# Two-layer hybrid network: RWKV recurrence, gated linear attention and conditioned normalisation

A Trainium2 kernel in Tile, and a series of changes to it. Each change is traced through the code, then its result is given.

The kernel records every engine operation in its own `Scheduler`, which reorders ready work by cost and then emits it through Tile. For each layer it forms modulation vectors, normalises the input into high and low fp32r halves, and projects them with streamed weights split the same way by `weights`. `rwkv_proj` leaves its results for each pair of heads in DRAM tiles, `rwkv_quad` runs the chunked recurrence on two pairs at a time, and `rwkv_end` normalises and gates the output. In `layer`, generators are advanced in turn: `order` mixes projection trips and fill work, and `rstep` advances the recurrence once `cnt` shows enough trips. Dependences follow the recorded order, and small pools with a few slots per tag bound the tiles that are live.

## The inputs

The reference program's inputs, by name, type and shape:

~~~text
x_prompt: float32 [1, 128, 2048]
x_sample: float32 [1, 512, 2048]
state_gla: float32 [1, 2, 2, 6, 64, 128]
state_rwkv: float32 [1, 2, 2, 12, 64, 64]
c: float32 [1, 2048]
c_ctx: float32 [2048]
w_mod: float32 [2, 2048, 6144]
b_mod: float32 [2, 6144]
norm_w: float32 [2, 2048]
w_in: float32 [2, 2048, 7056]
w_out: float32 [2, 2048, 2048]
gla_a2: float32 [2, 2, 16, 384]
gla_a_bias: float32 [2, 2, 384]
gla_norm_w: float32 [2, 768]
cm_norm_w: float32 [2, 512]
cm_ws: float32 [2, 4, 128, 128]
cm_bs: float32 [2, 4, 128]
rw_w0: float32 [2, 2, 768]
rw_w2: float32 [2, 2, 64, 768]
rw_a0: float32 [2, 2, 768]
rw_a2: float32 [2, 2, 64, 768]
rw_kk: float32 [2, 768]
rw_ka: float32 [2, 768]
rw_rk: float32 [2, 12, 64]
rw_gn_w: float32 [2, 768]
final_norm_w: float32 [2048]
~~~

## The kernel

This version passes the check below. Parts that the changes do not touch are left out, as marked.

~~~python
from contextlib import ExitStack, contextmanager, nullcontext
import concourse.bass as bass
import concourse.tile as tile
from concourse import mybir
from concourse._compat import with_exitstack
F32 = mybir.dt.float32
F32R = mybir.dt.float32r
AF = mybir.ActivationFunctionType
ALU = mybir.AluOpType
AX = mybir.AxisListType
PSUM = bass.MemoryType.PSUM
DRAM = bass.MemoryType.DRAM
D = 2048
KT = 16
NT = 640
HALF = 320
CTX = 128
DEPTH = 2
KAPPA = 0.60653065971263342
LN2 = 0.69314718055994531
C_GQ, C_GK, C_GV, C_GG, C_GL = 0, 384, 768, 1536, 2304
C_CU, C_CV, C_CG = 2320, 2832, 3344
C_RR, C_RK, C_RV, C_RG, C_RL = 3856, 4624, 5392, 6160, 6928
K_ID, K_BO, K_SEL, K_MF, K_MB, K_MK = 0, 128, 256, 258, 386, 514
K_SC, K_SG = 642, 967
K_END = 1287
BOOST = 100000
RSTEP = 1
GANG = True
NRAW, NHI, NLO, N6 = 5,3,3,6
TABW = 0
NPM = 2
PLAN = (0, 10, 10)
HOLD = 1.5
BURST = 0.8
LINGER = 0.15
SLK = 0.3
BV = 0.9
OB = 0
SLD = 0.5
# ... lines 41 to 43 left out
NMD = 1
PB = 0.3
def _mask(dims):
    m = 1
    for s, n in dims:
        if s == 0 or n == 1:
            continue
        if s == 1 and m == 1:
            m = (1 << n) - 1
            continue
        r, have = m, 1
        while have < n:
            t = min(have, n - have)
            r |= r << (s * t) if t == have else (r << (s * t))
            have += t
# ... lines 59 to 63 left out
class Scheduler:
    SEM = {"PE": 0.055, "ACT": 0.034, "DVE": 0.034, "POOL": 0.078, "SP": 0.026}
    RUNS = ((4, 0.009), (64, 0.011), (128, 0.013), (256, 0.018), (512, 0.027), (1024, 0.046), (2048, 0.084), (4096, 0.159))
    WINDOW, SHARE = 3.41333, 0.36
    def __init__(self, tc):
        nc = tc.nc
        self.tc = tc
        self.real = {"PE": nc.tensor, "ACT": nc.scalar, "DVE": nc.vector, "POOL": nc.gpsimd, "SP": nc.sync}
        self.ops, self.W, self.R = [], {}, {}
        self.tag, self.caps, self.psum, self.dram = {}, {}, set(), set()
        self.users, self.seen, self.head = {}, {}, {}
        self.mc = {}
        self.boost = 0
        self.gang = None
    @contextmanager
    def together(self):
        keep, self.gang = self.gang, [] if self.gang is None else self.gang
        yield
        self.gang = keep
    def engine(self, e):
        return _Engine(self, e)
    def pool(self, ctx, name, bufs, space=None):
        p = ctx.enter_context(self.tc.tile_pool(name=name, bufs=bufs, **({"space": space} if space else {})))
        return _Pool(self, p, name, bufs, space)
# ... lines 88 to 176 left out
    def either(self, *forms):
        _, e, fn, kw = forms[0]
        o = self.rec(e.e, fn, (), kw)
        wr = [kw["out"]]
        rd = [a for k, a in kw.items() if k != "out" and hasattr(a, "tensor")]
        alts = []
        for bias, f, n, k in forms:
            x = _Op()
            self.price(x, f.e, n, wr, rd, k)
            alts.append((bias, f.e, n, k, x.cost, x.tail, x.lock, x.tab))
        o.alts = alts
    def price(self, o, eng, fn, wr, rd, kw):
        def free(a):
            r = 1
            for s in a.shape[1:]:
                r *= int(s)
            return r
        o.mode, o.work, o.lock, o.tab = "full", 0.0, False, None
        if eng == "PE":
# ... lines 196 to 200 left out
            K, M, N = int(l.shape[0]), free(l), free(r)
# ... lines 202 to 268 left out
    def run(self):
# ... lines 270 to 299 left out
        def free_at(e, lock):
            return max(t[e], locked["POOL" if e == "DVE" else "DVE"]) if lock else t[e]
# ... lines 302 to 319 left out
        def take(a, k):
            i = a[k][1]
            a[k] = a[-1]
            a.pop()
            heapq.heapify(a)
            return i
        def choose_pe(a, s):
            if mode != "full":
                k = min(range(len(a)), key=lambda j: (ops[a[j][1]].mode != mode, ops[a[j][1]].mode == "full", a[j][0]))
                return take(a, k)
            big = [j for j in range(len(a)) if ops[a[j][1]].mode == "full"]
            if big and len(big) < len(a):
                small = [ops[x[1]] for x in a if ops[x[1]].mode != "full"]
                if s - min(o.ready for o in small) < HOLD and sum(sum(p.cost for p in o.gang) if o.gang else o.cost for o in small) < BURST:
                    return take(a, min(big, key=lambda j: a[j][0]))
                return take(a, min((j for j in range(len(a)) if ops[a[j][1]].mode != "full"), key=lambda j: a[j][0]))
            return heapq.heappop(a)[1]
# ... lines 337 to 339 left out
        while True:
# ... lines 341 to 367 left out
            for n, o in enumerate(o.gang or [o]):
# ... lines 369 to 409 left out
                for m in o.tiles:
                    left[m] -= 1
                    rel[m] = max(rel.get(m, 0.0), o.end + 0.05)
                    if left[m] == 0 and self.tag[m] is not None:
                        g = self.tag[m]
                        slots[g].append(rel[m])
                        admit(g)
        assert len(order) == len(ops), {g: len(w) for g, w in wait.items() if w}
        self.t, self.busy, self.sw, self.order = t, busy, sw, order
        for o in order:
            getattr(self.real[o.eng], o.fn)(*o.args, **o.kw)
class _Engine:
    def __init__(self, s, e):
        self.s, self.e = s, e
    def __getattr__(self, fn):
        return lambda *a, **k: self.s.rec(self.e, fn, a, k)
class _Pool:
    def __init__(self, s, p, name, bufs, space):
        self.s, self.p, self.name, self.bufs, self.space = s, p, name, bufs, space
    def tile(self, shape, dt, tag=None, name=None):
        k = {"tag": tag} if tag is not None else {}
        t = self.p.tile(shape, dt, name=name, **k)
        n = t.tensor.name
        g = None
        if self.bufs > 1 or tag is not None:
            g = (self.name, tag if tag is not None else name)
            self.s.caps[g] = self.bufs
        self.s.tag[n] = g
        if self.space == PSUM:
            self.s.psum.add(n)
        elif self.space == DRAM:
            self.s.dram.add(n)
        return t
@with_exitstack
def tile_hybrid(ctx: ExitStack, tc: tile.TileContext, I, O, layers=DEPTH, pairs=6, gpairs=3, cms=4, dbg=None):
    nc = tc.nc
    sch = Scheduler(tc)
    V, S, G, T, Q = [sch.engine(e) for e in ("DVE", "ACT", "POOL", "PE", "SP")]
    def mm(out, lhsT, rhs, start=True, stop=True):
        T.matmul(out=out, lhsT=lhsT, rhs=rhs, start=start, stop=stop, skip_group_check=True)
    together = sch.together if GANG else nullcontext
    def pool(n, b, space=None):
        return sch.pool(ctx, n, b, space)
    cst = pool("cst", 1)
    hp = pool("hp", KT)
    wraw = pool("wraw", NRAW)
    whi = pool("whi", NHI)
    wlo = pool("wlo", NLO)
    t640 = pool("t640", N6)
    t320 = pool("t320", 2)
    tss = pool("tss", 1)
    tset = pool("tset", 2)
    tbk = pool("tbk", 1)
    tmg = pool("tmg", 1)
    tgb = pool("tgb", 1)
    ts2 = pool("ts2", 1)
    ts3 = pool("ts3", NA2)
    tsm = pool("tsm", 7)
    tmod = pool("tmod", NMD)
    twin = pool("twin", 2)
    tw3 = pool("tw3", NW3)
    pz = pool("pz", 3, space=PSUM)
    pm = pool("pm", NPM, space=PSUM)
    pl = pool("pl", 5 - NPM, space=PSUM)
    dr = pool("dr", 1, space=DRAM)
    drr = pool("drr", 3, space=DRAM)
    drp = pool("drp", 6, space=DRAM)
    def T6():
        return t640.tile([128, NT], F32, tag="t", name="t640")
    def T3():
        return t320.tile([128, 320], F32, tag="t", name="t320")
    def W3():
        return tw3.tile([128, 325], F32, tag="t", name="tw3")
    def PM():
        return pm.tile([128, 512], F32, tag="m", name="pm")
    def PZ():
        return pz.tile([128, 512], F32, tag="z", name="pz")
    def PL():
        return pl.tile([128, 512], F32, tag="l", name="pl")
    def TS():
        return tsm.tile([128, 64], F32, tag="s", name="tsm")
    kc = cst.tile([128, K_SG], F32, name="kc")
    Q.dma_start(out=kc[:, 0:K_MF], in_=I["k_pack"][:, 0:K_MF])
    ident = kc[:, K_ID:K_ID + 128]
    bones = kc[:, K_BO:K_BO + 128]
    scanm = kc[:, K_SC:K_SC + 325]
    lnb = cst.tile([128, 2], F32, name="lnb")
    V.memset(lnb[:, 0:1], 1.0)
    V.memset(lnb[:, 1:2], 10.0 * LN2)
    ta = [cst.tile([128, NT], F32R, name=f"ta{r}") for r in range(2)]
    pv = [cst.tile([128, 128], F32, name=f"pv{l}") for l in range(layers)]
    pd = [cst.tile([128, 48], F32, name=f"pd{l}") for l in range(layers)]
    csp = cst.tile([128, KT, 32], F32, name="csp")
    modt = [cst.tile([128, 48, 2], F32, name=f"modt{l}") for l in range(layers)]
    amul = cst.tile([128, KT, 2], F32, name="amul")
    scar = [[cst.tile([128, 64], F32, name=f"scar{j}{d}") for d in range(2)] for j in range(2)]
    xr_d = dr.tile([NT, D], F32, name="xr_d")
    gate_d = [dr.tile([2, D], F32, name=f"gate_d{l}") for l in range(layers)]
    od = [[dr.tile([128, NT], F32, name=f"od{l}_{k}") for k in range(KT)] for l in range(layers)]
    lk = cst.tile([128, 32, 32], F32, name="lk")
    def tables():
        Q.dma_start(out=kc[:, K_MF:K_SG], in_=I["k_pack"][:, K_MF:K_SG])
        G.memset(lk, 0.0)
    def rows_to_columns(dst, parts):
        rows = T6()
        r0 = 0
        for ap in parts:
            for a, c0 in (ap if isinstance(ap, list) else [(ap, 0)]):
                n, w = a.shape
                Q.dma_start(out=rows[r0:r0 + n, c0:c0 + w], in_=a)
            r0 += n
        ps = PM()
        T.transpose(out=ps[:, 0:r0], in_=rows[0:r0, 0:128], identity=ident[0:r0, 0:r0])
        V.tensor_copy(out=dst, in_=ps[:, 0:r0])
    def params_norm(l):
        rows_to_columns(pv[l][:, 0:64], [I[n][l].rearrange("(r c) -> r c", c=128) for n in ("norm_w", "b_mod")])
# ... lines 526 to 537 left out
    def cond():
        cr = T6()
        Q.dma_start(out=cr[0:16, 0:128], in_=I["c_ctx"].rearrange("(r c) -> r c", c=128))
        Q.dma_start(out=cr[16:32, 0:128], in_=I["c"].rearrange("b (r c) -> (b r) c", c=128))
        ps = PM()
        T.transpose(out=ps[:, 0:32], in_=cr[0:32, 0:128], identity=ident[0:32, 0:32])
        cs = TS()
        V.tensor_copy(out=cs[:, 0:32], in_=ps[:, 0:32])
        th = TS()
        S.activation(out=th[:, 0:32], in_=cs[:, 0:32], func=AF.Tanh, scale=0.5)
        V.scalar_tensor_tensor(out=th[:, 0:32], in0=th[:, 0:32], scalar=1.0, in1=cs[:, 0:32], op0=ALU.add, op1=ALU.mult)
        V.memset(csp, 0.0)
        for b in range(2):
            V.tensor_scalar(out=csp[:, :, b], in0=th[:, 16 * b:16 * b + 16], scalar1=0.5, scalar2=None, op0=ALU.mult)
    def mod_pieces(ps, l, g, ks, first, last, big=False):
        for k in ks[::2]:
            if big:
                raw = mod_place(8 * g + k // 2).rearrange("p (j n) -> p j n", j=2)
            else:
                raw = wraw.tile([128, 4, 128], F32, tag="raw", name="raw").rearrange("p j n -> p (j n)").rearrange("p (j n) -> p j n", j=2)
            Q.dma_start(out=raw, in_=I["w_mod"][l, k * 128:(k + 2) * 128, g * 256:(g + 1) * 256].rearrange("(k p) n -> p k n", p=128))
            for i in range(2):
                j = (k + i) % 4
                sch.boost += BOOST if big else 0
                mm(ps[32 * j:32 * j + 32, 0:256], csp[:, k + i, :], raw[:, i, :], start=first, stop=last)
                sch.boost -= BOOST if big else 0
    def mod_end(l, g, sb, bcol, ps):
        for b in range(2):
            mm(ps[:, 2 * b:2 * b + 2], sb[:, 128 * b:128 * b + 128], kc[:, K_SEL:K_SEL + 2], start=(b == 0))
        V.tensor_tensor(out=modt[l][:, 2 * g:2 * g + 2, :], in0=ps[:, 0:4].rearrange("p (j c) -> p j c", c=2),
                        in1=bcol[:, 2 * g:2 * g + 2].unsqueeze(2).to_broadcast([128, 2, 2]), op=ALU.add)
    mplace = [0]
    def mod_place(n):
        m = mplace[0]
        mplace[0] += 1
        if m < RAW0 or m % 3 == 0:
            return hp.tile([128, NT], F32, tag="hi", name="mraw")[:, 0:512]
        m = (m - m // 3) % 28
        if m < 26:
            return xpart(m)
        return twin.tile([128, 3, HALF], F32, tag="w", name="xw").rearrange("p a t -> p (a t)")[:, 0:512]
    def mod_group(l, g, bcol):
        ps = PM()
        for n, ks in enumerate(P4):
            mod_pieces(ps, l, g, ks, n == 0, n == 3, True)
        sb = tmod.tile([128, 256], F32, tag="md", name="md")
        V.tensor_copy(out=sb, in_=ps[:, 0:256])
        mod_end(l, g, sb, bcol, PM())
    def mod_slow(l, groups, bcol):
        for g in groups:
            sb = tmod.tile([128, 256], F32, tag="md", name="md")
            for n, ks in enumerate(P4):
                ps = PM()
                mod_pieces(ps, l, g, ks, True, True)
                if n == 0:
                    V.tensor_copy(out=sb, in_=ps[:, 0:256])
                else:
                    V.tensor_tensor(out=sb, in0=sb, in1=ps[:, 0:256], op=ALU.add)
                yield
            mod_end(l, g, sb, bcol, PM())
    XSETS = (((tgb, "gb"), 5), ((tmg, "svu"), 5), ((tset, "ag"), 5), ((tset, "ag"), 5), ((tset, "ken"), 2), ((tset, "ken"), 2), ((tss, "ss"), 2))
    xset = [None]
    def xpart(n):
        for (p, t), k in XSETS:
            if n < k:
                break
            n -= k
        if n == 0:
            xset[0] = p.tile([128, {5: 2560, 2: 1280}[k]], F32, tag=t, name="x" + t)
        return xset[0][:, 512 * n:512 * n + 512]
    def x_tile(g, i):
        return xpart(XORD.index((g, i)))
    XORD = [(g, i) for g in (0, 1) for i in range(5)] + [(g, i) for i in range(5) for g in (2, 3)]
    def x_src(l, g, i):
        if l:
            src = xr_d[128 * i:128 * i + 128]
        else:
            src = I["x_prompt"][0] if i == 0 else I["x_sample"][0, 128 * i - 128:128 * i]
        return src[:, 512 * g:512 * g + 512]
    def rows_rstd(ssum, r, i0, i1):
        v = TS()
        V.tensor_reduce(out=v[:, i0:i1], in_=ssum[:, 4 * i0:4 * i1].rearrange("p (i g) -> p i g", g=4), axis=AX.X, op=ALU.add)
        rstd(r[:, i0:i1], v[:, i0:i1], 1.0 / D, 1e-6, (v[:, 8 + i0:8 + i1], v[:, 16 + i0:16 + i1]))
    def diagonals(r, i0, i1):
        t = lk.rearrange("p s t -> p (s t)")
        for i in range(i0, i1):
            V.tensor_scalar(out=t[:, 128 * i:128 * i + 128], in0=ident, scalar1=r[:, i:i + 1], scalar2=None, op0=ALU.mult)
        return [t[:, 128 * i:128 * i + 128] for i in range(i0, i1)]
    def turned(ys, dg, ks, ps0, ps1):
        c = ps0()
        for j, k in enumerate(ks):
# ... lines 629 to 642 left out
    def load_x():
# ... lines 644 to 651 left out
        for ks in P4:
# ... lines 653 to 657 left out
            for k, c, x in turned(ys, None, ks, PM, PL):
                xt = h[k] = hp.tile([128, NT], F32, tag="lo", name="lo")
# ... lines 660 to 662 left out
    def rstd(dst, src_ps, mul, eps, t=None):
        v = dst if t is None else t[0]
        V.tensor_scalar(out=v, in0=src_ps, scalar1=mul, scalar2=eps, op0=ALU.mult, op1=ALU.add)
        S.activation(out=dst, in_=v, func=AF.Sqrt)
        V.reciprocal(out=dst, in_=dst)
        if t is not None:
            u = t[1]
            V.tensor_tensor(out=u, in0=dst, in1=dst, op=ALU.mult)
            V.tensor_tensor(out=u, in0=u, in1=v, op=ALU.mult)
            V.tensor_scalar(out=u, in0=u, scalar1=-0.5, scalar2=1.5, op0=ALU.mult, op1=ALU.add)
            V.tensor_tensor(out=dst, in0=dst, in1=u, op=ALU.mult)
    SEG = ((0, 0, CTX), (1, CTX, NT))
    def halves(hi, lo, x, bv=BV):
        sch.either((0.0, S, "activation", dict(out=hi, in_=x, func=AF.Copy)), (bv, V, "tensor_copy", dict(out=hi, in_=x)))
        sub = dict(out=lo, in0=x, in1=hi.bitcast(F32), op=ALU.subtract)
        V.tensor_tensor(**sub)
    def split(x, k):
        hi = hp.tile([128, NT], F32R, tag="hi", name="hi")
        lo = hp.tile([128, NT], F32R, tag="lo", name="lo")
        halves(hi, lo, x)
        return hi, lo
    def h_prep(l, ks, src):
        k0, k1 = ks[0], ks[-1] + 1
        V.scalar_tensor_tensor(
            out=amul[:, k0:k1], in0=modt[l][:, 16 + k0:16 + k1, :], scalar=1.0,
            in1=pv[l][:, k0:k1].unsqueeze(2).to_broadcast([128, k1 - k0, 2]), op0=ALU.add, op1=ALU.mult)
        for k, c, x in src:
            y = T6()
            S.activation(out=y[:, 0:CTX], in_=c, func=AF.Identity, scale=amul[:, k, 0:1], bias=modt[l][:, k, 0:1])
            V.tensor_scalar(out=y[:, CTX:NT], in0=x, scalar1=amul[:, k, 1:2], scalar2=modt[l][:, k, 1:2], op0=ALU.mult, op1=ALU.add)
            yield k, split(y, k)
    side = []
    P4 = [[0, 1, 2, 3], [4, 5, 6, 7], [8, 9, 10, 11], [12, 13, 14, 15]]
    def weights(src, m, n=128, bv=BV):
        keep, sch.boost = sch.boost, 10 * BOOST
        raw = wraw.tile([128, 4, 128], F32, tag="raw", name="raw")
        Q.dma_start(out=raw[:, 0:m, 0:n], in_=src)
        hi = whi.tile([128, 4, 128], F32R, tag="whi", name="whi")
        lo = wlo.tile([128, 4, 128], F32R, tag="wlo", name="wlo")
        halves(hi[:, 0:m, 0:n], lo[:, 0:m, 0:n], raw[:, 0:m, 0:n], bv)
        sch.boost = keep
        return hi, lo
    def zpair():
        return [pz.tile([128, HALF], F32, tag="z", name="pz") for _ in range(2)]
    def pieces_of(ps, src, c0, n, h, pieces=P4):
        first, total, done = True, KT, 0
        for pcs in pieces:
# ... lines 710 to 718 left out
            yield
    def project(src, c0, n, h, pieces=P4):
        ps = zpair()
        for i, _ in enumerate(pieces_of(ps, src, c0, n, h, pieces)):
            if side and i % 2:
                next(side[0], None)
        return ps
    def evac(ps, dst, n=128, scale=None, eng=None):
        for w in range(2):
            o = dst[0:n, w * HALF:(w + 1) * HALF]
            if scale is None:
                S.copy(out=o, in_=ps[w][0:n, 0:HALF])
            else:
                S.activation(out=o, in_=ps[w][0:n, 0:HALF], func=AF.Copy, scale=scale)
    def gate2(ps):
        g = T6()
        for w in range(2):
            o = g[:, w * HALF:(w + 1) * HALF]
            S.activation(out=o, in_=ps[w][:, 0:HALF], func=AF.Tanh, scale=0.5)
            V.scalar_tensor_tensor(out=o, in0=o, scalar=1.0, in1=ps[w][:, 0:HALF], op0=ALU.add, op1=ALU.mult)
        return g
    def colsum(mat, src, w):
        ps = PM()
        mm(ps[:, 0:HALF], mat, src[:, w * HALF:(w + 1) * HALF])
        return ps[:, 0:HALF]
    def tok_major(src, dst):
        for a, n in ((0, 3), (3, 2)):
            ps = PM()
            for i in range(n):
                T.transpose(out=ps[:, i * 128:(i + 1) * 128], in_=src[:, (a + i) * 128:(a + i + 1) * 128], identity=ident)
            S.copy(out=dst[:, a * 128:(a + n) * 128], in_=ps[:, 0:n * 128])
    SP2 = ((0, 3), (3, 2))
    def row_scale(x, mul, eps):
        r = TS()
        sq = T6()
        S.activation(out=sq, in_=x, func=AF.Square)
        V.tensor_reduce(out=r[:, 0:5], in_=sq.rearrange("p (i c) -> p i c", c=128), axis=AX.X, op=ALU.add)
        rstd(r[:, 8:13], r[:, 0:5], mul, eps)
        x3 = x.rearrange("p (i c) -> p i c", c=128)
        V.tensor_tensor(out=x3, in0=x3, in1=r[:, 8:13].unsqueeze(2).to_broadcast([128, 5, 128]), op=ALU.mult)
    def product(out, a, b):
        f = dict(out=out, in0=a, in1=b, op=ALU.mult)
        V.tensor_tensor(**f)
    def rwkv_quad(l, P, wp, sts):
        ps2 = (2 * P, 2 * P + 1)
        wins = (wp, 1 - wp)
        k2 = 0.5 * KAPPA
        hq = [slice(64 * q, 64 * q + 64) for q in range(2)]
        p5 = TS()
        v3 = lambda t: t[:, 0:HALF].rearrange("p (c t) -> p c t", t=64)
        gb = tgb.tile([128, 2, 2, 5, 128], F32, tag="gb", name="gb")
        ags = [tset.tile([128, 2, 2, 5, 128], F32, tag="ag", name="ag") for _ in range(2)]
        kens = [tset.tile([128, 2, 2, 5, 64], F32, tag="ken", name="ken") for _ in range(2)]
        for j, p in enumerate(ps2):
            st = sts[p]
            w2a2 = low_rank(l, p)
            for d in range(2):
                fwd = d == 0
                tk = slice(HALF * wins[d], HALF * wins[d] + HALF)
                win = twin.tile([128, 3, HALF], F32, tag="w", name="win")
                Q.dma_start(out=win, in_=st["kr"][:, :, tk])
                K, KR, R = win[:, 0, :], win[:, 1, :], win[:, 2, :]
                lg = []
                for r in range(2):
                    ps = PL()
                    mm(ps[:, 0:HALF], w2a2[:, r, d, :], ta[r][:, tk], stop=False)
                    mm(ps[:, 0:HALF], w2a2[:, 2 + r, d, :], ta[r][:, tk], start=False)
                    lg.append(ps)
                sg = W3()[:, 0:325]
# ... lines 788 to 801 left out
                e3 = c3[:, :, inc]
                S.activation(out=e3, in_=e3, func=AF.Exp, scale=k2)
                V.tensor_copy(out=p5[:, 10 * j + 5 * d:10 * j + 5 * d + 5], in_=v3(e2)[:, :, 63 if fwd else 0])
                th = W3()
                S.activation(out=th[:, 0:HALF], in_=lg[1][:, 0:HALF], func=AF.Tanh, scale=0.5, bias=pd[l][:, 12 + 6 * d + p:13 + 6 * d + p])
                th = th[:, 0:HALF]
                ag = ags[d][:, j]
                rv = lambda t: t if fwd else t[:, :, ::-1]
                for q in range(2):
                    G.memset(ag[hq[1 - q], q], 0.0)
                    V.tensor_tensor(out=ag[hq[q], q, :, 0:64], in0=rv(v3(KR))[hq[q]], in1=rv(v3(e1))[hq[q]], op=ALU.mult)
                ki, kd = KR, K
                V.scalar_tensor_tensor(out=ki, in0=th, scalar=1.0, in1=KR, op0=ALU.add, op1=ALU.mult)
# ... lines 815 to 818 left out
                bk = tbk.tile([128, 5, 128], F32, tag="bk", name="bk")
                for q in range(2):
                    r = hq[q]
                    bc, kc_ = (slice(0, 64), slice(64, 128)) if q == 0 else (slice(64, 128), slice(0, 64))
                    V.scalar_tensor_tensor(out=bk[r, :, bc], in0=rv(v3(ki))[r], scalar=-0.5, in1=rv(e3)[r], op0=ALU.mult, op1=ALU.mult)
                    product(ag[r, q, :, 64:128], v3(R)[r], v3(e2)[r])
                    product(bk[r, :, kc_], v3(kd)[r], e3[r])
                mb, mk = (kc[:, a:a + 128] for a in ((K_MF, K_MF) if fwd else (K_MB, K_MK)))
                for c0, n in ((0, 3), (3, 2)):
                    pq = [PL(), PL()]
                    for c in range(n):
                        for q in range(2):
                            mm(pq[q][:, c * 128:(c + 1) * 128], bk[:, c0 + c, :], ag[:, q, c0 + c, :], start=(c == 0))
                    p3s = [x[:, 0:n * 128].rearrange("p (c t) -> p c t", t=128) for x in pq]
                    for q in range(2):
                        r = hq[q]
                        V.tensor_tensor(out=gb[r, j, d, c0:c0 + n, :], in0=p3s[q][r], in1=mb[r].unsqueeze(1).to_broadcast([64, n, 128]), op=ALU.mult)
                    for q in range(2):
                        r2 = hq[1 - q]
# ... lines 838 to 846 left out
            nsc = drr.tile([2, 2, 10, 32, 32], F32, tag="nsc", name="nsc")
# ... lines 848 to 852 left out
        svu = tmg.tile([128, 2, 2, 2, 5, 64], F32, tag="svu", name="svu")
        flat = svu.rearrange("p j d q c t -> p (j d q c t)")[0:104]
        W2 = flat[:, 0:1024]
        W = W2.rearrange("p (s i) -> p s i", i=32)
# ... lines 857 to 867 left out
        for j in range(2):
            wd = drr.tile([2, 2, 10, 32, 32], F32, tag="wd", name="wd")
            wdt = drr.tile([2, 10, 32, 32], F32, tag="wdt", name="wdt")
# ... lines 871 to 891 left out
        for j in range(2):
            with together():
                for x in range(10):
                    for q in range(2):
                        mm(pj[j][hi32[q], 32 * x:32 * x + 32], gx[j][lo32[q], x, 32:64], wtr[j][lo32[q], x, :], start=(x == 0))
        for j in range(2):
            for q in range(2):
                V.tensor_copy(out=wtr[j][hi32[q]], in_=pj[j][hi32[q], 0:320].rearrange("p (x s) -> p x s", s=32))
        pj = [PL(), PL()]
        for j in range(2):
            with together():
                for x in range(10):
                    for q in range(2):
                        mm(pj[j][lo32[q], 32 * x:32 * x + 32], wtr[j][hi32[q], x, :], wt0[j][hi32[q], x, :], start=(x == 0))
        for j in range(2):
            for q in range(2):
                S.copy(out=gx[j][lo32[q], :, 0:32], in_=wt0[j][lo32[q]])
                S.copy(out=gx[j][hi32[q], :, 32:64], in_=wt0[j][hi32[q]])
            for q in range(2):
                V.tensor_copy(out=gx[j][lo32[q], :, 32:64], in_=pj[j][lo32[q], 0:320].rearrange("p (x s) -> p x s", s=32))
        yield
        pos = lambda d, k: 4 - k if d else k
        start = ({0: "zero", 2: "state"}, {0: "state"}) if wp == 0 else ({0: "carry"}, {0: "carry", 3: "zero"})
        end = ({1: "out", 4: "carry"}, {4: "carry"}) if wp == 0 else ({4: None}, {2: None, 4: "out"})
        for j, p in enumerate(ps2):
            for d in range(2):
                for k, kind in start[d].items():
                    if kind == "zero":
                        for q in range(2):
                            G.memset(svu[hq[q], j, d, q, pos(d, k), :], 0.0)
                    elif kind == "state":
                        sr = TS()
                        Q.dma_start(out=sr, in_=I["state_rwkv"][0, l, d, 2 * p:2 * p + 2].rearrange("h v k -> (h v) k"))
                        ps = PL()
                        for q in range(2):
                            mm(ps[hq[q], 0:64], sr[hq[q], :], ident[hq[q], hq[q]])
                        for q in range(2):
                            S.copy(out=svu[hq[q], j, d, q, pos(d, k), :], in_=ps[hq[q], 0:64])
# ... lines 930 to 933 left out
        for k in range(5):
            X, Y = (PL().rearrange("p (a j d t) -> p a j d t", j=2, d=2, t=64) for _ in range(2))
            goes = [end[d].get(k, "next") for d in range(2)]
            s0p = ts2.tile([128, 2, 2, 64], F32, tag="s0p", name="s0p")
            sc = lambda d, j, q: p5[hq[q], 10 * j + 5 * d + pos(d, k):10 * j + 5 * d + pos(d, k) + 1]
            for d, j, q in four:
                if goes[d]:
                    S.activation(out=s0p[hq[q], j, d], in_=svu[hq[q], j, d, q, pos(d, k), :], func=AF.Copy, scale=sc(d, j, q))
            with together():
                for d, j, q in four:
                    mm(X[hq[q], 0, j, d], ags[d][:, j, q, pos(d, k), 0:64], svu[:, j, d, q, pos(d, k), :], start=(d == 0 and j == 0))
                for d, j, q in four:
                    mm(Y[hq[q], 1, j, d], ags[d][:, j, q, pos(d, k), 64:128], svu[:, j, d, q, pos(d, k), :], start=(d == 0 and j == 0))
            xs = ts2.tile([128, 2, 2, 64], F32, tag="xs", name="xs")
            V.tensor_copy(out=xs, in_=X[:, 0])
            with together():
                for d, j, q in four:
                    mm(X[hq[q], 1, j, d], gb[hq[q], j, d, pos(d, k), 0:64], xs[hq[q], j, d], start=False)
            for d in range(2):
                for q in range(2):
                    V.tensor_copy(out=svu[hq[q], :, d, q, pos(d, k), :], in_=X[hq[q], 1, :, d])
            with together():
                for d, j, q in four:
                    if goes[d]:
                        mm(Y[hq[q], 0, j, d], kens[d][:, j, q, pos(d, k), :], svu[:, j, d, q, pos(d, k), :], start=False)
                for d, j, q in four:
                    mm(Y[hq[q], 1, j, d], gb[hq[q], j, d, pos(d, k), 64:128], svu[hq[q], j, d, q, pos(d, k), :], start=False)
            for j, p in enumerate(ps2):
                for d in range(2):
                    if not goes[d]:
                        continue
                    so = TS() if goes[d] == "out" else None
                    for q in range(2):
                        dst = svu[hq[q], j, d, q, pos(d, k + 1), :] if goes[d] == "next" else scar[j][d][hq[q], :] if goes[d] == "carry" else so[hq[q], :]
                        V.scalar_tensor_tensor(out=dst, in0=Y[hq[q], 0, j, d], scalar=sc(d, j, q), in1=s0p[hq[q], j, d], op0=ALU.mult, op1=ALU.add)
                    if so is not None:
                        ps = PL()
                        for q in range(2):
                            mm(ps[hq[q], 0:64], so[hq[q], :], ident[hq[q], hq[q]])
                        s2 = TS()
                        S.copy(out=s2, in_=ps[:, 0:64])
                        Q.dma_start(out=O["new_rwkv"][0, l, d, 2 * p:2 * p + 2].rearrange("h v k -> (h v) k"), in_=s2)
            for d in range(2):
                S.copy(out=ags[d][:, :, 0, pos(d, k), 0:64], in_=Y[:, 1, :, d])
            yield
        for j, p in enumerate(ps2):
            for d in range(2):
                tk = slice(HALF * wins[d], HALF * wins[d] + HALF)
                yd = sts[p]["yd"][tk, d, :]
                for q in range(2):
                    Q.dma_start(out=yd[:, 64 * q:64 * q + 64].rearrange("(c t) v -> t c v", t=64), in_=ags[d][64 * q:64 * q + 64, j, 0, :, 0:64])
    def rwkv_proj(l, p, h, st, zk=None, zr=None):
        wi = I["w_in"][l]
        kr = st["kr"] = drp.tile([128, 3, NT], F32, tag="kr", name="kr")
        vnd = st["vn"] = drp.tile([NT, 128], F32, tag="vn", name="vnd")
        vg = st["vg"] = drp.tile([128, 2, NT], F32, tag="vg", name="vg")
        st["yd"] = drp.tile([NT, 2, 128], F32, tag="yd", name="yd")
        st["pb"] = drp.tile([128, 2, NT], F32, tag="pb", name="pb")
        K = T6()
        evac(zk or project(wi, C_RK + 128 * p, 128, h), K)
        Q.dma_start(out=kr[:, 0, :], in_=K)
        KR = T6()
        for w in range(2):
            tk = slice(w * HALF, (w + 1) * HALF)
            u = T3()[:, 0:HALF]
            S.activation(out=u, in_=K[:, tk], func=AF.Square, scale=pv[l][:, 74 + p:75 + p])
            ps = PM()
            mm(ps[:, 0:HALF], bones, u)
            u = T3()[:, 0:HALF]
            V.tensor_scalar(out=u, in0=ps[:, 0:HALF], scalar1=1e-24, scalar2=None, op0=ALU.max)
# ... lines 1004 to 1006 left out
        Q.dma_start(out=kr[:, 1, :], in_=KR)
        yield
        R = T6()
        evac(zr or project(wi, C_RR + 128 * p, 128, h), R)
        Q.dma_start(out=kr[:, 2, :], in_=R)
        yield
        VT = T6()
        evac(project(wi, C_RV + 128 * p, 128, h), VT)
        VN = T6()
        tok_major(VT, VN)
        Q.dma_start(out=vnd.rearrange("(i t) c -> t i c", t=128), in_=VN.rearrange("p (i c) -> p i c", c=128))
        Q.dma_start(out=vg[:, 0, :], in_=VT)
        yield
        g2 = gate2(project(wi, C_RG + 128 * p, 128, h))
        Q.dma_start(out=vg[:, 1, :], in_=g2)
        yield
    def low_rank(l, p):
        w2a2 = tmg.tile([128, 4, 2, 128], F32R, tag="w2a2", name="w2a2")
        for r, n in ((0, "rw_w2"), (1, "rw_a2")):
            raw = W3()[:, 0:256].rearrange("p (d c) -> p d c", d=2)
            for e in range(2):
                Q.dma_start(out=raw[64 * e:64 * e + 64], in_=I[n][l, :, :, 128 * p:128 * p + 128].rearrange("d r c -> r d c"))
            V.tensor_copy(out=w2a2[:, r], in_=raw)
            V.tensor_tensor(out=w2a2[:, 2 + r], in0=raw, in1=w2a2[:, r].bitcast(F32), op=ALU.subtract)
        return w2a2
    def rwkv_all(l, sts):
        late = []
        for P in range(pairs // 2):
            for w in range(2):
                for n, _ in enumerate(rwkv_quad(l, P, w, sts)):
                    if n == 4 and w == 0:
                        while late:
                            rwkv_end(l, *late.pop(0))
                    yield 2 * P + 1
            late += [(2 * P, sts[2 * P]), (2 * P + 1, sts[2 * P + 1])]
            yield min(2 * P + 3, pairs - 1)
        while late:
            rwkv_end(l, *late.pop(0))
        yield 0
    def rwkv_end(l, p, st):
        for a, n in ((0, 2), (2, 2), (4, 1)):
            tk = slice(a * 128, (a + n) * 128)
            nw = n * 128
            def both(src, d3):
                r = []
                for j in range(2):
                    x = W3()[:, 0:nw]
                    if d3:
                        Q.dma_start(out=x.rearrange("p (i c) -> p i c", c=128), in_=st[src][tk, j, :].rearrange("(i t) c -> t i c", t=128))
                    else:
                        Q.dma_start(out=x, in_=st[src][:, j, tk])
                    r.append(x)
                return r
            Y, t = both("yd", True)
            V.tensor_tensor(out=Y, in0=Y, in1=t, op=ALU.add)
            v3 = lambda x: x.rearrange("p (h v) -> p h v", v=64)
            m = TS()
            V.tensor_reduce(out=m[:, 0:2 * n], in_=v3(Y), axis=AX.X, op=ALU.add)
            V.scalar_tensor_tensor(out=v3(Y), in0=m[:, 0:2 * n].unsqueeze(2).to_broadcast([128, 2 * n, 64]), scalar=-1.0 / 64, in1=v3(Y),
                                   op0=ALU.mult, op1=ALU.add)
            S.activation(out=t, in_=Y, func=AF.Square)
            V.tensor_reduce(out=m[:, 16:16 + 2 * n], in_=v3(t), axis=AX.X, op=ALU.add)
            rstd(m[:, 32:32 + 2 * n], m[:, 16:16 + 2 * n], 1.0 / 64, 64e-5)
            V.tensor_tensor(out=v3(Y), in0=v3(Y), in1=m[:, 32:32 + 2 * n].unsqueeze(2).to_broadcast([128, 2 * n, 64]), op=ALU.mult)
            pb, t = both("pb", False)
            V.tensor_tensor(out=pb, in0=pb, in1=t, op=ALU.add)
            vt, g2 = both("vg", False)
            ps = PL()
            mm(ps[:, 0:nw], bones, pb)
            V.tensor_tensor(out=vt, in0=vt, in1=ps[:, 0:nw], op=ALU.mult)
            ps = PL()
            for i in range(n):
                T.transpose(out=ps[:, i * 128:(i + 1) * 128], in_=Y[:, i * 128:(i + 1) * 128], identity=ident)
            V.scalar_tensor_tensor(out=vt, in0=ps[:, 0:nw], scalar=pv[l][:, 92 + p:93 + p], in1=vt, op0=ALU.mult, op1=ALU.add)
            V.scalar_tensor_tensor(out=vt, in0=vt, scalar=0.5, in1=g2, op0=ALU.mult, op1=ALU.mult)
            Q.dma_start(out=od[l][10 + p][:, tk], in_=vt)
    def gla_decay(l, h):
        gsc = T3()[:, 0:HALF]
        Q.dma_start(out=gsc, in_=I["k_pack"][:, K_SG:K_SG + HALF])
        LR = T6()
        evac(project(I["w_in"][l], C_GL, 16, h), LR, n=16)
        yield
        for hd in range(2 * gpairs):
            a2 = ts3.tile([16, 128], F32, tag="a2", name="a2")
# ... lines 1091 to 1107 left out
            g = drp.tile([128, NT], F32, tag="gl", name="gl")
# ... lines 1109 to 1111 left out
    def gla_pair(l, P, h):
        wi = I["w_in"][l]
        xr = []
        for c0, sc in ((C_GQ, 0.125), (C_GK, None)):
# ... lines 1116 to 1126 left out
            g = drr.tile([128, NT], F32, tag="xr", name="xr")
            Q.dma_start(out=g, in_=x)
            xr.append(g)
        for j in range(2):
# ... lines 1131 to 1174 left out
            ss = tss.tile([128, 10, 128], F32, tag="ss", name="ss")
            fin = tmg.tile([128, 128], F32, tag="fin", name="fin")
# ... lines 1177 to 1205 left out
            def adv(rr, c, dst):
                V.scalar_tensor_tensor(out=dst, in0=ss[rr, c, :], scalar=p10[rr, c:c + 1], in1=dst, op0=ALU.mult, op1=ALU.add)
# ... lines 1208 to 1268 left out
    KORD = [0, 1, 2, 3, 4, 5, 10, 11, 12, 13, 6, 7, 8, 14, 9, 15]
    def gate_rows(l):
        ps = PM()
        gt = TS()
        V.tensor_copy(out=gt[:, 0:32].rearrange("p (b k) -> p k b", b=2), in_=modt[l][:, 32:48, :])
        T.transpose(out=ps[0:32, 0:128], in_=gt[:, 0:32], identity=ident)
        g = T3()
        V.tensor_copy(out=g[0:32, 0:128], in_=ps[0:32, 0:128])
        Q.dma_start(out=gate_d[l].rearrange("b (k c) -> (b k) c", c=128), in_=g[0:32, 0:128])
# ... lines 1278 to 1345 left out
    def layer(l, h, sts, zk, zr):
        def steps(n, g):
            return [g] * n
# ... lines 1349 to 1355 left out
        order, proj = [], []
        for p in range(0, pairs, 2):
            a, b = (rwkv_proj(l, p + j, h, sts[p + j], *(() if p + j else (zk, zr))) for j in range(2))
            proj.append([(p, a)] * 3 + [(p + 1, b)] * 3 + [(p, a), (p + 1, b)] * 2)
        for r, k in zip(proj, PLAN):
            f = [fill.pop(0) for _ in range(min(k, len(fill)))]
            n = len(f)
            while r or f:
                if r:
                    order.append(r.pop(0))
                while f and len(f) * 10 > n * len(r):
                    order.append((None, f.pop(0)))
        order += [(None, g) for g in fill]
        rg, rdone, need = rwkv_all(l, sts), pairs == 0, 1
        cnt = {}
        def rstep():
            nonlocal rdone, need
            sch.boost = BOOST
            need = next(rg, None)
            rdone = need is None
            sch.boost = 0
        for p, g in order:
            next(g, None)
            if p is not None:
                cnt[p] = cnt.get(p, 0) + 1
            for _ in range(RSTEP):
                if not rdone and cnt.get(need, 0) >= 3:
                    rstep()
        while not rdone:
            rstep()
    cond()
    params_norm(0)
    xt = load_x()
    bcol = [pv[l][:, 16:64] for l in range(layers)]
    for l in range(layers):
        h = {}
        sts = [{} for _ in range(6)]
        ps = zpair()
        zk = [PL(), PL()] if pairs else None
        gord = (0, 1, 2, 3) if l == 0 else (3, 2, 0, 1)
        pcs = [P4[g] for g in gord]
        turn = iter(range(KT))
        zr = [PZ(), PL()] if pairs and l == 0 else None
        first = [pieces_of(ps, I["w_in"][l], C_RL, 128, h, pcs)]
        if pairs:
            first.append(pieces_of(zk, I["w_in"][l], C_RK, 128, h, pcs))
        if zr:
            first.append(pieces_of(zr, I["w_in"][l], C_RR, 128, h, pcs))
        for g in gord:
            if l == 0:
                for b in range(2):
                    for c in (0, 8):
                        mod_group(0, 2 * g + b + c, bcol[0])
                    ks = P4[g][2 * b:2 * b + 2]
                    h.update(h_prep(l, ks, ((k, xt[k][:, 0:CTX], xt[k][:, CTX:NT]) for k in ks)))
            else:
                h.update(h_prep(l, P4[g], turned(ys, dg, P4[g], PM, lambda: (PL, PZ, PM)[next(turn) % 3]())))
            for f in first:
                next(f)
# ... lines 1415 to 1434 left out
        def sides():
            for t in todo:
                yield from t
                if t is todo[0]:
                    gate_rows(l)
# ... lines 1440 to 1477 left out
_INS = ["x_prompt", "x_sample", "state_gla", "state_rwkv", "c", "c_ctx", "w_mod", "b_mod", "norm_w", "w_in", "w_out",
        "gla_a2", "gla_a_bias", "gla_norm_w", "cm_norm_w", "cm_ws", "cm_bs", "rw_w0", "rw_w2", "rw_a0", "rw_a2",
        "rw_kk", "rw_ka", "rw_rk", "rw_gn_w", "final_norm_w"]
_OUTS = [("y_prompt", (1, 128, 2048)), ("y_sample", (1, 512, 2048)),
         ("new_gla", (1, 2, 2, 6, 64, 128)), ("new_rwkv", (1, 2, 2, 12, 64, 64))]
def kernel(**inputs):
# ... lines 1484 to 1492 left out
    for name, a in data.items():
        arrays[f"in_{name}"] = a
        ins[name] = nc.dram_tensor(f"in_{name}", a.shape, _mybir.dt.from_np(a.dtype), kind="ExternalInput").ap()
    for name, shape in _OUTS:
        outs[name] = nc.dram_tensor(f"out_{name}", shape, _mybir.dt.float32, kind="ExternalOutput").ap()
# ... lines 1498 to 1502 left out
~~~

## The check

Each version is built for the chip and then run in the instruction-level simulator with its race detector on. The run must end, and the outputs must be finite and agree with the reference within bounds. A version can fail by a data race (a PSUM bank conflict among them), a semaphore race, a deadlock, NaN or inf, wrong values, a read of memory that it has not written, or a refusal by the build. The simulator fills memory that was never written with NaN and refuses most reads of bytes that still belong to an earlier tile. Tile gives a tile its slot at its first write; tiles of one tag take their slots in the order in which the code first writes them, while other ready work may be reordered; a deadlock over slots is found when the kernel is built.

## Change 1, to the kernel above

~~~diff
--- before.py
+++ after.py
@@ -549,18 +549,17 @@
         V.memset(csp, 0.0)
         for b in range(2):
             V.tensor_scalar(out=csp[:, :, b], in0=th[:, 16 * b:16 * b + 16], scalar1=0.5, scalar2=None, op0=ALU.mult)
-    def mod_pieces(ps, l, g, ks, first, last, big=False):
+    def mod_pieces(ps, l, g, ks, first, last):
         for k in ks[::2]:
-            if big:
-                raw = mod_place(8 * g + k // 2).rearrange("p (j n) -> p j n", j=2)
-            else:
-                raw = wraw.tile([128, 4, 128], F32, tag="raw", name="raw").rearrange("p j n -> p (j n)").rearrange("p (j n) -> p j n", j=2)
-            Q.dma_start(out=raw, in_=I["w_mod"][l, k * 128:(k + 2) * 128, g * 256:(g + 1) * 256].rearrange("(k p) n -> p k n", p=128))
+            raw = mod_place(8 * g + k // 2).rearrange("p (j n) -> p j n", j=2)
+            Q.dma_start(out=raw, in_=mod_src(l, g, k))
             for i in range(2):
                 j = (k + i) % 4
-                sch.boost += BOOST if big else 0
+                sch.boost += BOOST
                 mm(ps[32 * j:32 * j + 32, 0:256], csp[:, k + i, :], raw[:, i, :], start=first, stop=last)
-                sch.boost -= BOOST if big else 0
+                sch.boost -= BOOST
+    def mod_src(l, g, k):
+        return I["w_mod"][l, k * 128:(k + 2) * 128, g * 256:(g + 1) * 256].rearrange("(k p) n -> p k n", p=128)
     def mod_end(l, g, sb, bcol, ps):
         for b in range(2):
             mm(ps[:, 2 * b:2 * b + 2], sb[:, 128 * b:128 * b + 128], kc[:, K_SEL:K_SEL + 2], start=(b == 0))
@@ -579,16 +578,24 @@
     def mod_group(l, g, bcol):
         ps = PM()
         for n, ks in enumerate(P4):
-            mod_pieces(ps, l, g, ks, n == 0, n == 3, True)
+            mod_pieces(ps, l, g, ks, n == 0, n == 3)
         sb = tmod.tile([128, 256], F32, tag="md", name="md")
         V.tensor_copy(out=sb, in_=ps[:, 0:256])
         mod_end(l, g, sb, bcol, PM())
     def mod_slow(l, groups, bcol):
         for g in groups:
             sb = tmod.tile([128, 256], F32, tag="md", name="md")
-            for n, ks in enumerate(P4):
+            for n in range(2):
+                raws = []
+                for k in range(8 * n, 8 * n + 8, 2):
+                    raw = wraw.tile([128, 4, 128], F32, tag="raw", name="raw").rearrange("p j n -> p (j n)").rearrange("p (j n) -> p j n", j=2)
+                    Q.dma_start(out=raw, in_=mod_src(l, g, k))
+                    raws.append(raw)
                 ps = PM()
-                mod_pieces(ps, l, g, ks, True, True)
+                with sch.together():
+                    for i in range(8):
+                        j = i % 4
+                        mm(ps[32 * j:32 * j + 32, 0:256], csp[:, 8 * n + i, :], raws[i // 2][:, i % 2, :], start=i < 4, stop=i >= 4)
                 if n == 0:
                     V.tensor_copy(out=sb, in_=ps[:, 0:256])
                 else:
~~~

`mod_slow` now loads the weights of each half group into four `wraw` tiles and issues eight gang-scheduled matmuls into one `ps`, halving its PSUM pieces and yields, while `mod_pieces` keeps only the boosted form. Two things are to be checked: whether four `raw` tiles held for one gang always fit among the five `wraw` slots that `weights` also uses, and whether `start=i < 4` makes each quadrant sum exactly its two products.

`for k in range(8 * n, 8 * n + 8, 2)` takes four `raw` tiles, and the eight `mm` calls that read them are recorded before the next `yield`. `weights` loads its own `raw` and reads it only in `halves`, before it returns; only `hi` and `lo` leave it. In the recorded order the gang therefore holds 4 of `NRAW` = 5 slots beside no tile of `weights`. `admit` lets a later tile of the tag go first only while a slot stays free for each earlier one, so the earliest unfinished operation always finds its slot and no circle forms.

`csp[:, 8 * n + i, :]` has 32 columns, so step `i` writes the 32 partitions of quadrant `j = i % 4`, 256 columns of one bank. Steps 0 to 3 start, one in each quadrant; steps 4 to 7 add. The Trainium skill, page "PSUM — Partial Sum Buffer", limits a start's clearing to the bank and the quadrants written. Quadrant `j` thus sums products `8n + j` and `8n + j + 4`. `raws[i // 2][:, i % 2, :]` is row block `8n + i`, so the two halves cover all 16.

Verdict: it passes the check.

Result: the version passed the check.

## Change 2, on top of change 1

This one passes the check and is taken as given; some later changes start from it.

~~~diff
--- before.py
+++ after.py
@@ -25,7 +25,8 @@
 K_SC, K_SG = 642, 967
 K_END = 1287
 BOOST = 100000
-RSTEP = 1
+RSTEP = 9
+AHEAD = 8
 GANG = True
 NRAW, NHI, NLO, N6 = 5,3,3,6
 TABW = 0
@@ -464,7 +465,8 @@
     tgb = pool("tgb", 1)
     ts2 = pool("ts2", 1)
     ts3 = pool("ts3", NA2)
-    tsm = pool("tsm", 7)
+    tsm = pool("tsm", 5)
+    tsr = pool("tsr", 4)
     tmod = pool("tmod", NMD)
     twin = pool("twin", 2)
     tw3 = pool("tw3", NW3)
@@ -486,6 +488,8 @@
         return pz.tile([128, 512], F32, tag="z", name="pz")
     def PL():
         return pl.tile([128, 512], F32, tag="l", name="pl")
+    def TR():
+        return tsr.tile([128, 64], F32, tag="r", name="tsr")
     def TS():
         return tsm.tile([128, 64], F32, tag="s", name="tsm")
     kc = cst.tile([128, K_SG], F32, name="kc")
@@ -600,8 +604,9 @@
                     V.tensor_copy(out=sb, in_=ps[:, 0:256])
                 else:
                     V.tensor_tensor(out=sb, in0=sb, in1=ps[:, 0:256], op=ALU.add)
+                    mod_end(l, g, sb, bcol, PM())
                 yield
-            mod_end(l, g, sb, bcol, PM())
+                yield
     XSETS = (((tgb, "gb"), 5), ((tmg, "svu"), 5), ((tset, "ag"), 5), ((tset, "ag"), 5), ((tset, "ken"), 2), ((tset, "ken"), 2), ((tss, "ss"), 2))
     xset = [None]
     def xpart(n):
@@ -771,11 +776,8 @@
         wins = (wp, 1 - wp)
         k2 = 0.5 * KAPPA
         hq = [slice(64 * q, 64 * q + 64) for q in range(2)]
-        p5 = TS()
+        p5 = TR()
         v3 = lambda t: t[:, 0:HALF].rearrange("p (c t) -> p c t", t=64)
-        gb = tgb.tile([128, 2, 2, 5, 128], F32, tag="gb", name="gb")
-        ags = [tset.tile([128, 2, 2, 5, 128], F32, tag="ag", name="ag") for _ in range(2)]
-        kens = [tset.tile([128, 2, 2, 5, 64], F32, tag="ken", name="ken") for _ in range(2)]
         for j, p in enumerate(ps2):
             st = sts[p]
             w2a2 = low_rank(l, p)
@@ -812,6 +814,11 @@
                 th = W3()
                 S.activation(out=th[:, 0:HALF], in_=lg[1][:, 0:HALF], func=AF.Tanh, scale=0.5, bias=pd[l][:, 12 + 6 * d + p:13 + 6 * d + p])
                 th = th[:, 0:HALF]
+                if (j, d) == (0, 0):
+                    yield
+                    gb = tgb.tile([128, 2, 2, 5, 128], F32, tag="gb", name="gb")
+                    ags = [tset.tile([128, 2, 2, 5, 128], F32, tag="ag", name="ag") for _ in range(2)]
+                    kens = [tset.tile([128, 2, 2, 5, 64], F32, tag="ken", name="ken") for _ in range(2)]
                 ag = ags[d][:, j]
                 rv = lambda t: t if fwd else t[:, :, ::-1]
                 for q in range(2):
@@ -927,7 +934,7 @@
                         for q in range(2):
                             G.memset(svu[hq[q], j, d, q, pos(d, k), :], 0.0)
                     elif kind == "state":
-                        sr = TS()
+                        sr = TR()
                         Q.dma_start(out=sr, in_=I["state_rwkv"][0, l, d, 2 * p:2 * p + 2].rearrange("h v k -> (h v) k"))
                         ps = PL()
                         for q in range(2):
@@ -977,7 +984,7 @@
                         ps = PL()
                         for q in range(2):
                             mm(ps[hq[q], 0:64], so[hq[q], :], ident[hq[q], hq[q]])
-                        s2 = TS()
+                        s2 = TR()
                         S.copy(out=s2, in_=ps[:, 0:64])
                         Q.dma_start(out=O["new_rwkv"][0, l, d, 2 * p:2 * p + 2].rearrange("h v k -> (h v) k"), in_=s2)
             for d in range(2):
@@ -1038,15 +1045,27 @@
         return w2a2
     def rwkv_all(l, sts):
         late = []
-        for P in range(pairs // 2):
-            for w in range(2):
-                for n, _ in enumerate(rwkv_quad(l, P, w, sts)):
-                    if n == 4 and w == 0:
-                        while late:
-                            rwkv_end(l, *late.pop(0))
-                    yield 2 * P + 1
-            late += [(2 * P, sts[2 * P]), (2 * P + 1, sts[2 * P + 1])]
-            yield min(2 * P + 3, pairs - 1)
+        quads = [(P, w) for P in range(pairs // 2) for w in range(2)]
+        gens = [rwkv_quad(l, P, w, sts) for P, w in quads]
+        for i, (P, w) in enumerate(quads):
+            if i == 0:
+                next(gens[0])
+                yield 1
+            n = 0
+            for _ in gens[i]:
+                n += 1
+                if n == 4 and w == 0:
+                    while late:
+                        rwkv_end(l, *late.pop(0))
+                yield 2 * P + 1
+                if n == AHEAD and i + 1 < len(quads):
+                    yield 2 * quads[i + 1][0] + 1
+                    next(gens[i + 1])
+            if w:
+                late += [(2 * P, sts[2 * P]), (2 * P + 1, sts[2 * P + 1])]
+            if i + 1 < len(quads):
+                yield 2 * quads[i + 1][0] + 1
+        yield -1
         while late:
             rwkv_end(l, *late.pop(0))
         yield 0
@@ -1067,7 +1086,7 @@
             Y, t = both("yd", True)
             V.tensor_tensor(out=Y, in0=Y, in1=t, op=ALU.add)
             v3 = lambda x: x.rearrange("p (h v) -> p h v", v=64)
-            m = TS()
+            m = TR()
             V.tensor_reduce(out=m[:, 0:2 * n], in_=v3(Y), axis=AX.X, op=ALU.add)
             V.scalar_tensor_tensor(out=v3(Y), in0=m[:, 0:2 * n].unsqueeze(2).to_broadcast([128, 2 * n, 64]), scalar=-1.0 / 64, in1=v3(Y),
                                    op0=ALU.mult, op1=ALU.add)
@@ -1386,7 +1405,7 @@
             if p is not None:
                 cnt[p] = cnt.get(p, 0) + 1
             for _ in range(RSTEP):
-                if not rdone and cnt.get(need, 0) >= 3:
+                if not rdone and (cnt.get(need, 0) >= 3 if need >= 0 else cnt.get(pairs - 1, 0) >= 4):
                     rstep()
         while not rdone:
             rstep()
~~~

## Change 3, on top of change 2

~~~diff
--- before.py
+++ after.py
@@ -604,9 +604,8 @@
                     V.tensor_copy(out=sb, in_=ps[:, 0:256])
                 else:
                     V.tensor_tensor(out=sb, in0=sb, in1=ps[:, 0:256], op=ALU.add)
-                    mod_end(l, g, sb, bcol, PM())
                 yield
-                yield
+            mod_end(l, g, sb, bcol, PM())
     XSETS = (((tgb, "gb"), 5), ((tmg, "svu"), 5), ((tset, "ag"), 5), ((tset, "ag"), 5), ((tset, "ken"), 2), ((tset, "ken"), 2), ((tss, "ss"), 2))
     xset = [None]
     def xpart(n):
@@ -776,8 +775,11 @@
         wins = (wp, 1 - wp)
         k2 = 0.5 * KAPPA
         hq = [slice(64 * q, 64 * q + 64) for q in range(2)]
-        p5 = TR()
+        p5 = TS()
         v3 = lambda t: t[:, 0:HALF].rearrange("p (c t) -> p c t", t=64)
+        gb = tgb.tile([128, 2, 2, 5, 128], F32, tag="gb", name="gb")
+        ags = [tset.tile([128, 2, 2, 5, 128], F32, tag="ag", name="ag") for _ in range(2)]
+        kens = [tset.tile([128, 2, 2, 5, 64], F32, tag="ken", name="ken") for _ in range(2)]
         for j, p in enumerate(ps2):
             st = sts[p]
             w2a2 = low_rank(l, p)
@@ -976,7 +978,7 @@
                 for d in range(2):
                     if not goes[d]:
                         continue
-                    so = TS() if goes[d] == "out" else None
+                    so = TR() if goes[d] == "out" else None
                     for q in range(2):
                         dst = svu[hq[q], j, d, q, pos(d, k + 1), :] if goes[d] == "next" else scar[j][d][hq[q], :] if goes[d] == "carry" else so[hq[q], :]
                         V.scalar_tensor_tensor(out=dst, in0=Y[hq[q], 0, j, d], scalar=sc(d, j, q), in1=s0p[hq[q], j, d], op0=ALU.mult, op1=ALU.add)
@@ -1086,7 +1088,7 @@
             Y, t = both("yd", True)
             V.tensor_tensor(out=Y, in0=Y, in1=t, op=ALU.add)
             v3 = lambda x: x.rearrange("p (h v) -> p h v", v=64)
-            m = TR()
+            m = TS()
             V.tensor_reduce(out=m[:, 0:2 * n], in_=v3(Y), axis=AX.X, op=ALU.add)
             V.scalar_tensor_tensor(out=v3(Y), in0=m[:, 0:2 * n].unsqueeze(2).to_broadcast([128, 2 * n, 64]), scalar=-1.0 / 64, in1=v3(Y),
                                    op0=ALU.mult, op1=ALU.add)
@@ -1405,7 +1407,7 @@
             if p is not None:
                 cnt[p] = cnt.get(p, 0) + 1
             for _ in range(RSTEP):
-                if not rdone and (cnt.get(need, 0) >= 3 if need >= 0 else cnt.get(pairs - 1, 0) >= 4):
+                if not rdone and cnt.get(need, 0) >= 3:
                     rstep()
         while not rdone:
             rstep()
~~~

The change moves `p5` and `m` to `TS`, `so` to `TR`, repeats the `gb`, `ags` and `kens` allocations at the top of `rwkv_quad`, restores `mod_end`'s place and simplifies the step test. Two things are to be checked: whether five `tsm` slots suffice with the `p5` of two quads live, and whether the twice-allocated tiles leave every write and read on the same tile.

Two `p5` tiles are live together only from `n == AHEAD`, eight steps into a quad, to that quad's end. `m` belongs to `rwkv_end`, called at `n == 4` with one `p5` live, or after the last quad with none. `sr`, `so` and `s2` come from `tsr`. `row_scale`, `rows_rstd` and `gate_rows` each take one `TS` tile inside a single call. By the printed users the recorded order thus needs 2 + 1 of five slots, which leaves room for `p10`, whose allocation is in a line left out; `admit` lets a later tile go first only while a slot stays free for each earlier one, so no circle forms.

The version it starts from bound `gb`, `ags` and `kens` nowhere before `if (j, d) == (0, 0):`, so no line ahead of it can use them. The tiles made at the top are rebound there unwritten and, having no first write, claim neither the one `tgb` slot nor the two of each `tset` tag. Every write and read uses the second set.

`yield -1` now meets `cnt.get(-1, 0)`, which is 0. The last `rwkv_end` calls therefore run in `while not rdone:`, after every projection trip is recorded.

Verdict: it passes the check.

Result: the version passed the check.

## Change 4, on top of change 2

~~~diff
--- before.py
+++ after.py
@@ -604,9 +604,8 @@
                     V.tensor_copy(out=sb, in_=ps[:, 0:256])
                 else:
                     V.tensor_tensor(out=sb, in0=sb, in1=ps[:, 0:256], op=ALU.add)
-                    mod_end(l, g, sb, bcol, PM())
                 yield
-                yield
+            mod_end(l, g, sb, bcol, PM())
     XSETS = (((tgb, "gb"), 5), ((tmg, "svu"), 5), ((tset, "ag"), 5), ((tset, "ag"), 5), ((tset, "ken"), 2), ((tset, "ken"), 2), ((tss, "ss"), 2))
     xset = [None]
     def xpart(n):
@@ -776,8 +775,11 @@
         wins = (wp, 1 - wp)
         k2 = 0.5 * KAPPA
         hq = [slice(64 * q, 64 * q + 64) for q in range(2)]
-        p5 = TR()
+        p5 = TS()
         v3 = lambda t: t[:, 0:HALF].rearrange("p (c t) -> p c t", t=64)
+        gb = tgb.tile([128, 2, 2, 5, 128], F32, tag="gb", name="gb")
+        ags = [tset.tile([128, 2, 2, 5, 128], F32, tag="ag", name="ag") for _ in range(2)]
+        kens = [tset.tile([128, 2, 2, 5, 64], F32, tag="ken", name="ken") for _ in range(2)]
         for j, p in enumerate(ps2):
             st = sts[p]
             w2a2 = low_rank(l, p)
@@ -976,7 +978,7 @@
                 for d in range(2):
                     if not goes[d]:
                         continue
-                    so = TS() if goes[d] == "out" else None
+                    so = TR() if goes[d] == "out" else None
                     for q in range(2):
                         dst = svu[hq[q], j, d, q, pos(d, k + 1), :] if goes[d] == "next" else scar[j][d][hq[q], :] if goes[d] == "carry" else so[hq[q], :]
                         V.scalar_tensor_tensor(out=dst, in0=Y[hq[q], 0, j, d], scalar=sc(d, j, q), in1=s0p[hq[q], j, d], op0=ALU.mult, op1=ALU.add)
~~~

The change moves `p5` to `TS` and `so` to `TR`, adds a second allocation of `gb`, `ags` and `kens` at the top of `rwkv_quad`, and puts `mod_end` back after the loop. Two things are to be checked: whether the earlier, rebound `gb`, `ags` and `kens` tiles claim no slot, and whether `tsm` with five slots can hold overlapping `p5` tiles beside its other users.

At the top of `rwkv_quad`, `gb`, `ags` and `kens` are made by `tile()` calls, and the names are bound again under `if (j, d) == (0, 0):`. The version it starts from had only that second binding, so no line before it can touch the names. The first tiles are never written, and a slot is given at the first write. One `gb` per quad asks for the single `tgb` slot, two `ags` and two `kens` for the two slots of their tags, and all accesses go to this second set, which is made after the running quad is exhausted.

`p5` is written before the new `yield`, so from `n == AHEAD` two `p5` tiles hold two of five `tsm` slots. `sr`, `so`, `s2` and `m` all come from `TR`. `row_scale`, `rows_rstd` and `gate_rows` take one `TS` tile within a single call, which makes three and leaves room for `p10`, whose allocation is in a line left out. The older `p5` is last read by `sc(d, j, q)` in its own quad, whose printed lines ask for no further `TS` tile, so its release waits on no later `tsm` slot.

Verdict: it passes the check.

Result: the version passed the check.

## Change 5, on top of change 2

~~~diff
--- before.py
+++ after.py
@@ -976,7 +976,7 @@
                 for d in range(2):
                     if not goes[d]:
                         continue
-                    so = TS() if goes[d] == "out" else None
+                    so = TR() if goes[d] == "out" else None
                     for q in range(2):
                         dst = svu[hq[q], j, d, q, pos(d, k + 1), :] if goes[d] == "next" else scar[j][d][hq[q], :] if goes[d] == "carry" else so[hq[q], :]
                         V.scalar_tensor_tensor(out=dst, in0=Y[hq[q], 0, j, d], scalar=sc(d, j, q), in1=s0p[hq[q], j, d], op0=ALU.mult, op1=ALU.add)
~~~

The change takes the outgoing state tile `so` in `rwkv_quad` from the `tsr` pool instead of `tsm`. Two things are to be checked: whether four `tsr` slots always let `so` and `s2` be written while the `p5` of the current and next quad are held, and whether the first-write order of `p5`, `sr`, `so`, `s2` and `m` under that tag admits no circular wait.

`TR` serves `p5`, `sr`, `so`, `s2` and `m`. A quad is opened ahead only at `n == AHEAD` of the one before it, so at most two `p5` are held. `so` is written by two `scalar_tensor_tensor` calls and read by two `mm` calls; `s2` is then copied from `ps` and read by one DMA. Even with `so` and `s2` overlapping in time, that is 2 + 2 = 4 of four slots. For its slot, the `so` for the next `j` waits for no more than that copy or that DMA.

`admit` lets a later tile of the tag go first only while a slot stays free for each earlier one. `sr` is loaded and read by its two `mm` calls before another tile of the tag is taken, which gives at most three live. When `s2` is first written, the last read of `so` is already recorded: again three. `m` is taken at `n == 4`, before the ahead step at 8, beside one `p5`, or after the last quad beside none. The earliest unfinished operation therefore always finds fewer than four older live tiles, and no wait leads back to itself.

Verdict: it passes the check.

Result: the version passed the check.

## Change 6, on top of change 2

~~~diff
--- before.py
+++ after.py
@@ -976,7 +976,7 @@
                 for d in range(2):
                     if not goes[d]:
                         continue
-                    so = TS() if goes[d] == "out" else None
+                    so = TR() if goes[d] == "out" else None
                     for q in range(2):
                         dst = svu[hq[q], j, d, q, pos(d, k + 1), :] if goes[d] == "next" else scar[j][d][hq[q], :] if goes[d] == "carry" else so[hq[q], :]
                         V.scalar_tensor_tensor(out=dst, in0=Y[hq[q], 0, j, d], scalar=sc(d, j, q), in1=s0p[hq[q], j, d], op0=ALU.mult, op1=ALU.add)
@@ -1065,7 +1065,6 @@
                 late += [(2 * P, sts[2 * P]), (2 * P + 1, sts[2 * P + 1])]
             if i + 1 < len(quads):
                 yield 2 * quads[i + 1][0] + 1
-        yield -1
         while late:
             rwkv_end(l, *late.pop(0))
         yield 0
@@ -1405,7 +1404,7 @@
             if p is not None:
                 cnt[p] = cnt.get(p, 0) + 1
             for _ in range(RSTEP):
-                if not rdone and (cnt.get(need, 0) >= 3 if need >= 0 else cnt.get(pairs - 1, 0) >= 4):
+                if not rdone and cnt.get(need, 0) >= 3:
                     rstep()
         while not rdone:
             rstep()
~~~

The change takes `so` from `tsr`, removes the `yield -1` before the last `rwkv_end` calls, and drops the step test that served it. Two things are to be checked: whether four `tsr` slots serve `so` and `s2` beside two live `p5` tiles, and whether `rwkv_proj` has written both parts of `vg` for the last two pairs before the final `rwkv_end` calls are issued.

At most two quads are open, so two `p5` sit in `tsr`. `so` is read by both its `mm` calls before `s2` is first written, so the four slots hold even if they overlap.

`rwkv_proj` writes `vg[:, 0, :]` on its third trip and `vg[:, 1, :]` on its fourth. The last two quads wait only for `cnt[5] >= 3`, and with nothing yielded after the last quad the generator runs on into `while late:` under that same test. The group's entries are three of pair 4, three of pair 5, then 4, 5, 4, 5; the 10 in `PLAN` sets one fill entry after each, if `fill` still holds ten. Pair 5's third trip, a fill, pair 4's fourth and a fill each let `RSTEP` = 9 steps through: 36 before pair 5's fourth trip. The printed yields make 7 a quad, and more may stand in lines left out. With Y yields after the opening, 8 or more, the quad before the last two also stops at `n == AHEAD` until `cnt[5] >= 3`; its rest and the last two quads then take 3Y - 4 steps, which is within 36 up to Y = 13.

`rwkv_end` for pair 5 thus records its load of `st["vg"][:, 1, tk]` before the write, which must then wait behind the read. All 128 by 256 elements are unwritten, so the load reads NaN.

Verdict: it produces NaN or inf.

Result: the version produced NaN or inf.

~~~text
NonfiniteError: vg_1784 has 32768 nan elements, 100%
~~~

## Change 7, to the kernel above

~~~diff
--- before.py
+++ after.py
@@ -464,7 +464,8 @@
     tgb = pool("tgb", 1)
     ts2 = pool("ts2", 1)
     ts3 = pool("ts3", NA2)
-    tsm = pool("tsm", 7)
+    tsm = pool("tsm", 5)
+    tsr = pool("tsr", 4)
     tmod = pool("tmod", NMD)
     twin = pool("twin", 2)
     tw3 = pool("tw3", NW3)
@@ -486,6 +487,8 @@
         return pz.tile([128, 512], F32, tag="z", name="pz")
     def PL():
         return pl.tile([128, 512], F32, tag="l", name="pl")
+    def TR():
+        return tsr.tile([128, 64], F32, tag="r", name="tsr")
     def TS():
         return tsm.tile([128, 64], F32, tag="s", name="tsm")
     kc = cst.tile([128, K_SG], F32, name="kc")
~~~

The change cuts pool `tsm` from seven slots to five and adds a four-slot pool `tsr` with a helper `TR` that nothing shown calls. Two things are to be checked: whether every `TS` tile, with `p5` held through a quad beside `sr`, `so`, `s2` and `m`, gets a slot among five without a circular wait, and whether a pool without tiles is accepted by the build.

`p5 = TS()` lives to the last `sc(d, j, q)` of its quad, and `rwkv_all` exhausts one `rwkv_quad` before it starts the next, so one slot is held for long. Beside it, `sr` is read by two `mm` calls right after its load. `so` is read by two `mm` calls recorded before `s2` is written, and `s2` by one DMA: even overlapping, `p5`, `so` and `s2` make three. `m` belongs to `rwkv_end`, a plain call between two steps of a quad or after the last one, so `p5` and `m` make at most two. `row_scale`, `rows_rstd` and `gate_rows` take one tile within a call, and `cond` takes two before any quad exists. Five slots cover these counts and leave room for `p10`, whose allocation is in a line left out, and `admit` lets a later tile go first only while a slot stays free for each earlier one, so no tile waits on a later one.

`tsr = pool("tsr", 4)` enters a `tile_pool` on the same context stack as the other pools. `_Pool.__init__` only stores its arguments; `caps` and `tag` are filled in `tile`, which only `TR` would call on this pool. With no tile there is no tag to size, no first write and no slot, so nothing is placed or refused.

Verdict: it passes the check.

Result: the version passed the check.
